# A change to a kernel

A Trainium2 kernel in raw Bass. Each change is traced through the code before it is run; then its result is given, and at the end why.

## The inputs

From the reference program:

~~~python
D_MODEL = 1024
BATCH = 1
SEQ = 128
DEPTH = 2
DEC_BATCH = 1
DEC_SEQ = 128
PAST_LEN = 128
GRID_W = 64
N_EVEN = (DEPTH + 1) // 2
N_ODD = DEPTH // 2
MLA_HEADS = 8
QK_NOPE = 64
QK_ROPE = 32
QK_HEAD = QK_NOPE + QK_ROPE
V_HEAD = 64
Q_LORA = 256
KV_LORA = 128
ROPE_THETA = 10000.0
MLA_WIDTH = MLA_HEADS * V_HEAD
SC_GROUPS = 8
SC_WIDTH = D_MODEL // 2
SC_KERNEL = 3
IN0_WIDTH = Q_LORA + KV_LORA + QK_ROPE + 3 * SC_WIDTH
IN0_SPLITS = (Q_LORA, Q_LORA + KV_LORA, Q_LORA + KV_LORA + QK_ROPE,
              Q_LORA + KV_LORA + QK_ROPE + SC_WIDTH, Q_LORA + KV_LORA + QK_ROPE + 2 * SC_WIDTH)
CONF_KERNEL = 31
D_FF = 2816
N_EXPERTS = 8
TOP_K = 2
D_FF_EXPERT = 3584
Q_BLOCK = 128
EPS = 1e-6
kernel_name = "hybrid_mla_shortconv_conformer_moe_dit_step"
~~~

The reference program's inputs, by name, type and shape:

~~~text
x_prompt: float32 [1, 128, 1024]
x_sample: float32 [1, 128, 1024]
cache_ckv: float32 [1, 1, 128, 128]
cache_kpe: float32 [1, 1, 128, 32]
c: float32 [1, 1024]
c_ctx: float32 [1024]
ada_w: float32 [2, 1024, 6144]
ada_b: float32 [2, 6144]
norm_mix: float32 [2, 1024]
norm_ffn: float32 [2, 1024]
w_in: float32 [1, 1024, 1952]
q_a_norm: float32 [1, 256]
w_qb: float32 [1, 256, 768]
kv_a_norm: float32 [1, 128]
w_kvb: float32 [1, 128, 1024]
q_norm: float32 [1, 96]
k_norm: float32 [1, 96]
w_sc: float32 [1, 3, 512]
w_o: float32 [1, 1024, 1024]
ffn_gu: float32 [1, 1024, 5632]
ffn_down: float32 [1, 2816, 1024]
conv_pw1: float32 [1, 1024, 2048]
conv_pw1_b: float32 [1, 2048]
conv_dw: float32 [1, 31, 1024]
conv_dw_b: float32 [1, 1024]
conv_ln_g: float32 [1, 1024]
conv_ln_b: float32 [1, 1024]
conv_pw2: float32 [1, 1024, 1024]
conv_pw2_b: float32 [1, 1024]
router: float32 [1, 1024, 8]
moe_gu: float32 [1, 8, 1024, 7168]
moe_down: float32 [1, 8, 3584, 1024]
~~~

## The kernel

This version passes the check below. Parts that the changes do not touch are left out, as marked.

~~~python
import concourse.bass as bass
from concourse import mybir
from contextlib import ExitStack
F32 = mybir.dt.float32
F32R = mybir.dt.float32r
I32 = mybir.dt.int32
ALU = mybir.AluOpType
ACT = mybir.ActivationFunctionType
AX = mybir.AxisListType.X
P = 128
D = 1024
KT = D // P
KH = KT // 2
TILES = 2
HEADS, NOPE, ROPE, VH = 8, 64, 32, 64
QK = NOPE + ROPE
# ... lines 17 to 21 left out
D_FF, D_FFE, EXPERTS = 2816, 3584, 8
UNIT = 256
UC = UNIT // P
EPS = 1e-6
SCALE = float(QK) ** -0.5
# ... lines 27 to 31 left out
C_ID, C_BEFORE, C_ONES, C_IOTA = 0, P, 2 * P, 3 * P
# ... lines 33 to 36 left out
C_END = C_SUMB + 2 * P
# ... lines 38 to 56 left out
def plan():
# ... lines 58 to 76 left out
    order.extend([("wo", h, kh) for h in (0, 1) for kh in (0, 1)])
# ... lines 78 to 82 left out
    order.extend([("pw2", h, kh) for h in (0, 1) for kh in (0, 1)])
# ... lines 84 to 86 left out
STREAM = {p: n for n, p in enumerate(ORDER)}
DIRECT = [p for p in ORDER if p[0] == "ada"]
SPLIT = [p for p in ORDER if p[0] != "ada"]
NUM = {p: n for n, p in enumerate(SPLIT)}
DNUM = {p: n for n, p in enumerate(DIRECT)}
N_DENSE = len(ORDER)
N_SPLIT = len(SPLIT)
UNITS_E = D_FFE // UNIT
STREAM_E = ffn_stream(UNITS_E)
NUM_E = {p: n for n, p in enumerate(STREAM_E)}
# ... lines 97 to 102 stand in the diff
def build(nc, t, outs):
    ctx = ExitStack()
    with ctx:
        def sb(name, shape, dt=F32, where=None):
            return (where or ctx).enter_context(nc.sbuf_tensor(name, shape, dt))
        ring = ExitStack()
        raw = sb("raw", [P, RAWS, PIECE], where=ring)
# ... lines 110 to 114 left out
        hidH = sb("hidH", [P, KT, TILES * P], F32R)
        hidL = sb("hidL", [P, KT, TILES * P], F32R)
        gate = sb("gate", [P, TILES, D])
        ph = ExitStack()
        upH = sb("upH", [P, 2, UC, TILES * P], F32R, where=ph)
        upL = sb("upL", [P, 2, UC, TILES * P], F32R, where=ph)
        ph.close()
        ph = ExitStack()
        vTpad = sb("vTpad", [P, SCC, TILES, P + 2], where=ph)
        ph.close()
        sb("up_space", [P, 4 * UC * TILES * P])
        const = sb("const", [P, C_END])
# ... lines 127 to 134 left out
        router_w = sb("router_w", [P, KT, EXPERTS])
        ph = ExitStack()
        z0 = sb("z0", [P, TILES, Z0], where=ph)
        kv_lat = sb("kv_lat", [P, 3, KV_LORA], where=ph)
        kpe_c = sb("kpe_c", [P, ROPE], where=ph)
        kv_gain = sb("kv_gain", [P, KV_LORA], where=ph)
        q_gain = sb("q_gain", [P, QK], where=ph)
        k_gain = sb("k_gain", [P, QK], where=ph)
        vals = sb("vals", [P, 3, HEADS, VH], where=ph)
        qT = sb("qT", [QK, TILES, HEADS, P], where=ph)
        kT = sb("kT", [QK, 3, HEADS, P], where=ph)
        work = sb("work", [P, 3 * HEADS * P], where=ph)
        ph.close()
        ph = ExitStack()
        act = sb("act", [P, 2, TILES, UNIT], where=ph)
        ph.close()
        ph = ExitStack()
        ag = sb("ag", [P, 2, TILES, 512], where=ph)
        uT = sb("uT", [P, KT, TILES, P + 2 * PAD], where=ph)
        sg = sb("sg", [P, UC, TILES, P], where=ph)
        sq = sb("sq", [P, KT, TILES * P], where=ph)
        diag = sb("diag", [P, DIAGS, P], where=ph)
        stat = sb("stat", [P, 2, TILES * P], where=ph)
        pw2_b = sb("pw2_b", [1, D], where=ph)
        ph.close()
# ... lines 160 to 176 stand in the diff
        bank = ctx.enter_context(nc.psum_tensor("bank", [P, 8, 512], F32))
        ident = const[:, C_ID:C_ID + P]
        hid4 = hid[:, :, :].rearrange("p k (t n) -> p k t n", t=TILES)
        xhat = hid[:, :, :].rearrange("p k n -> p (k n)").rearrange("p (t d) -> p t d", t=TILES)
        stage = hid[:, :, :].rearrange("p k n -> p (k n)").rearrange("p (w t n) -> p w t n", w=2, t=TILES)
        gbT = gate[:, :, :].rearrange("p t d -> p (t d)")[:, 0:SCC * TILES * P].rearrange(
# ... lines 183 to 191 left out
        def S(name):
            if name not in sems:
                sems[name] = ctx.enter_context(nc.semaphore(name))
            return sems[name]
# ... lines 196 to 204 left out
        def cat(ap):
            return ap.rearrange("p a b -> p (a b)")
# ... lines 207 to 220 left out
        def width(piece):
# ... lines 222 to 225 left out
            if piece[0] == "win" and piece[1] == 0:
                return KH * Z0
            return PIECE
        def gu_parts(w_gu, ff, u, kh):
            v = w_gu.rearrange("(h k p) n -> h p k n", p=P, k=KH)[kh]
            return v[:, :, u * UNIT:(u + 1) * UNIT], v[:, :, ff + u * UNIT:ff + (u + 1) * UNIT]
        def col_part(w, kh, c0, cw):
            return w.rearrange("(h k p) n -> h p k n", p=P, k=KH)[kh][:, :, c0:c0 + cw]
# ... lines 234 to 237 left out
        def _(sp):
            def load(n, piece):
# ... lines 240 to 248 left out
                if kind in ("ffn", "pw1") and piece[1] != "d":
                    w, ff = (t["ffn_gu"][0], D_FF) if kind == "ffn" else (t["conv_pw1"][0], D)
                    dst = w_slot(raw, slot, (KH, 2, UNIT))
                    g, u = gu_parts(w, ff, piece[2], "ab".index(piece[1]))
                    sp.dma_start(dst[:, :, 0, :], g).then_inc(arrived, 16)
                    sp.dma_start(dst[:, :, 1, :], u).then_inc(arrived, 16)
                    return 32
                if kind == "ffn":
                    dst = w_slot(raw, slot, (UC, D))
                    src = t["ffn_down"][0].rearrange("(u c p) n -> u p c n", p=P, c=UC)[piece[2]]
                elif kind == "ada":
                    (l, c), kh = piece[1], piece[2]
                    dst = w_slot(raw, slot, (KH, 512))
                    src = col_part(t["ada_w"][l], kh, c * 512, 512)
                elif kind == "win":
                    c0, cw = W_CHUNK[piece[1]]
                    dst = w_slot(raw, slot, (KH, cw))
                    src = col_part(t["w_in"][0], piece[2], c0, cw)
                elif kind == "qb":
                    dst = w_slot(raw, slot, (2, HEADS * QK))
                    src = t["w_qb"][0].rearrange("(k p) n -> p k n", p=P)
                elif kind == "kvb":
                    dst = w_slot(raw, slot, (1, D))
                    src = t["w_kvb"][0].rearrange("(k p) n -> p k n", p=P)
                else:
                    w = t["w_o"][0] if kind == "wo" else t["conv_pw2"][0]
                    dst = w_slot(raw, slot, (KH, 512))
                    src = col_part(w, piece[2], piece[1] * 512, 512)
                sp.dma_start(dst, src).then_inc(arrived, 16)
# ... lines 278 to 280 left out
            def expert_load(e, first, i, free):
# ... lines 282 to 285 left out
                if kind == "d":
                    src = t["moe_down"][0].rearrange("e (u c p) n -> e u p c n", p=P, c=UC)
                    sp.dma_start(w_slot(raw, slot, (UC, D)), src[bass.ds(e, 1), u]).then_inc(arrived, 16)
                else:
                    kh = "ab".index(kind)
                    v = t["moe_gu"][0].rearrange("e (h k p) n -> e h p k n", p=P, k=KH)[bass.ds(e, 1), kh]
                    dst = w_slot(raw, slot, (KH, 2, UNIT))
                    c0 = u * UNIT
                    sp.dma_start(dst[:, :, 0, :], v[:, :, :, c0:c0 + UNIT]).then_inc(arrived, 16)
                    sp.dma_start(dst[:, :, 1, :], v[:, :, :, D_FFE + c0:D_FFE + c0 + UNIT]).then_inc(arrived, 16)
            def experts(passes):
# ... lines 297 to 308 left out
                with sp.Fori(1 if lead else 0, EXPERTS) as e:
                    for i in range(PER_E):
                        expert_load(e, first, i,
                                    lambda: sp.wait_ge(S("piece_used"), e * PER_E + (split + i - RAWS + 1)))
# ... lines 313 to 327 left out
        def expert_value(first, i):
# ... lines 329 to 331 left out
            passes = (first - N_DENSE) // (EXPERTS * PER_E)
            return slot_total(slot) + passes * EXPERTS * per + within, per
        @block.gpsimd
        def _(pool):
# ... lines 336 to 341 left out
            def gate_bias(i):
                l, c0 = i // 2, (2 if i % 2 == 0 else 5) * D
                src = t["ada_b"][l:l + 1, c0:c0 + D].partition_broadcast(P)
# ... lines 345 to 348 left out
                for tt in range(TILES):
                    pool.dma_start(gate[:, tt, :], src).then_inc(S("gate_bias"), 16)
# ... lines 351 to 366 left out
        def _(a):
            st = Steps(a)
            a.dma_start(const[:, :], t["table"]).then_inc(S("const_in"), 16)
# ... lines 370 to 379 left out
            for name, src in rows.items():
                a.dma_start(prow[ROWS[name]:ROWS[name] + src.shape[0], 0, :], src).then_inc(S("rows_in"), 16)
            a.dma_start(prow[0:96, 1, :], t["ada_b"].rearrange("l (r f) -> (l r) f", f=P)).then_inc(S("rows_in"), 16)
            for half in range(2):
                src = t["conv_dw"][0].rearrange("j (r f) -> (j r) f", f=P)[half * 124:(half + 1) * 124, :]
                a.dma_start(prow[0:124, 2 + half, :], src).then_inc(S("rows_in"), 16)
# ... lines 386 to 394 left out
            def high_part(n, w=PIECE):
# ... lines 396 to 399 left out
                a.activation(high[:, n % SPLITS, 0:w], raw[:, m % RAWS, 0:w], ACT.Copy).then_inc(S("high_ready"), 1)
# ... lines 401 to 457 left out
            def head_transposes_out(i):
                dst = qT[:, i] if i < 2 else kT[:, i - 2]
# ... lines 460 to 463 left out
            def values_out(i):
                b0 = (4, 0, 2)[i]
                a.wait_ge(S("heads_in"), 3 + i)
                src = cat(bank[:, b0:b0 + 2, :]).rearrange("p (h d) -> p h d", h=HEADS)[:, :, NOPE:]
# ... lines 468 to 524 left out
            for u in range(n_units):
# ... lines 526 to 534 left out
                for v in ([u - 1] if u >= 1 else []) + ([u] if u + 1 == n_units else []):
# ... lines 536 to 538 left out
                    src = bank[:, 6, :].rearrange("p (t c n) -> p c t n", t=TILES, c=UC)
                    st.mark(a.activation(upH[:, v % 2].rearrange("p c (t n) -> p c t n", t=TILES), src, ACT.Copy),
# ... lines 541 to 544 left out
            def glu_gate(u):
# ... lines 546 to 548 left out
                for c in range(UC):
                    k = u * UC + c
                    src = bank[:, 4:6, (UC + c) * P:(UC + c + 1) * P]
                    st.mark(a.activation(sg[:, c], src, ACT.Sigmoid,
# ... lines 553 to 562 left out
            for u in range(4):
# ... lines 564 to 568 left out
                for tt in range(TILES):
                    st.mark(a.activation(ag[:, u % 2, tt, :], bank[:, 2 * (u % 2) + tt, :], ACT.Copy), "ag_ready")
# ... lines 571 to 575 left out
            for k in range(DVE_TILES, KT):
                for j in range(TAPS):
# ... lines 578 to 580 left out
                    st.mark(a.activation(diag[:, i % DIAGS, :], ident, ACT.Copy,
# ... lines 582 to 598 left out
            for tt in range(TILES):
                st.mark(a.activation(hidH[:, :, tt * P:(tt + 1) * P], hid4[:, :, tt, :], ACT.Copy), "hid_high")
            named("pw2", 1, 1)
            def first_expert(kind, u):
# ... lines 603 to 606 left out
                a.activation(high[:, m % SPLITS, :], raw[:, n % RAWS, :], ACT.Copy).then_inc(S("high_ready"), 1)
# ... lines 608 to 611 left out
            first_expert("a", 1)
            for tt in range(TILES):
                a.wait_ge(S("tok_T"), tt + 1)
                st.mark(a.activation(tokH[:, tt, :], cat(bank[:, 2 * tt:2 * tt + 2, :]), ACT.Copy), "tok_high")
            a.wait_ge(S("top2_diff"), 1)
            st.mark(a.activation(small[:, 2:4], small[:, 0:2], ACT.Exp), "top2_exp")
# ... lines 618 to 632 stand in the diff
                    value, per = expert_value(first, i)
                    a.wait_ge(S(f"raw_in{n % RAWS}"), e * per + value)
                    a.wait_ge(S("piece_used"), e * PER_E + (m - SPLITS + 1))
                    a.activation(high[:, m % SPLITS, :], raw[:, n % RAWS, :], ACT.Copy).then_inc(S("high_ready"), 1)
                def silu(e, u):
                    a.wait_ge(S("piece_used"), e * PER_E + (split + NUM_E[("b", u)] + 1))
                    a.activation(eact[:, u % 2, :], bank[:, u % 2, 0:UNIT], ACT.Silu).then_inc(S("e_silu"), 1)
                def act_high(e, w):
                    a.wait_ge(S("e_T"), e * UNITS_E + (ge * UNITS_E + w + 1))
                    if w >= 2:
                        a.wait_ge(S("piece_used"), e * PER_E + (split + NUM_E[("d", w - 2)] + 1))
                    a.activation(upH[:, w % 2, :, 0:P], bank[:, 2 + w % 2, 0:UNIT].rearrange(
                        "p (c n) -> p c n", c=UC), ACT.Copy).then_inc(S("e_high"), 1)
                def parts(e, i0, i1, last=True):
                    for i in range(i0, i1):
                        if i < PER_E:
# ... lines 649 to 670 stand in the diff
                            S("out_high"), 1)
                    if not last:
                        parts(e, PER_E + LEAD - 1, PER_E + LEAD, last)
                        silu(e + 1, 0)
# ... lines 675 to 687 stand in the diff
            with a.If(most > 1):
                experts(N_DENSE + EXPERTS * PER_E, N_SPLIT + EXPERTS * PER_E, 1)
        @block.vector
        def _(v):
            st = Steps(v)
# ... lines 693 to 698 left out
            def mean_square(i):
                v.wait_ge(S("sum_sq"), 2 * i + 2)
                st.do(v.tensor_scalar(small[:, 0:2], small[:, 16:18], 1.0 / D, EPS, ALU.mult, ALU.add), "ms_ready")
# ... lines 702 to 706 left out
            def gain_scale(i):
# ... lines 708 to 710 left out
                st.do(v.scalar_tensor_tensor(aff[:, :, :], mod[:, l, 2 * w + 1], 1.0, g, ALU.add, ALU.mult),
                      "aff_ready")
            def modulate_context(i):
                l, w = i // 2, i % 2
                v.wait_ge(S("xhat_T"), i + 1)
                for k in range(KT):
                    st.mark(v.tensor_scalar(hid4[:, k, 0, :], bank[:, k // 4, (k % 4) * P:(k % 4 + 1) * P],
                                            aff[:, k, 0:1], mod[:, l, 2 * w, k, 0:1], ALU.mult, ALU.add),
                            "hid_ctx" if k == KT - 1 else "hid_parts")
            def hidden_low(high_count):
                for tt in range(TILES):
                    v.wait_ge(S("hid_high"), high_count + tt + 1)
                    st.mark(v.tensor_tensor(hidL[:, :, tt * P:(tt + 1) * P], hid4[:, :, tt, :],
                                            hidH[:, :, tt * P:(tt + 1) * P].bitcast(F32), ALU.subtract), "hid_low")
# ... lines 725 to 732 left out
            def mod_out(chunk, b):
                l, c = chunk
                v.wait_ge(S("ada_summed"), ada_n[0])
                dst = mod[:, l, {0: 0, 1: 1, 3: 2, 4: 3}[c // 2], (c % 2) * 4:(c % 2) * 4 + 4, :]
                bias = ada_bT[:, l * 48 + c * 4:l * 48 + c * 4 + 4].unsqueeze(2).to_broadcast([P, 4, 2])
                st.do(v.tensor_tensor(dst, bank[:, b, 0:8].rearrange("p (k c) -> p k c", c=2), bias, ALU.add),
                      "ada_out")
            def gate_out(chunk, b):
                c0 = (chunk[1] % 2) * 512
# ... lines 742 to 744 left out
                for tt in range(TILES):
                    dst = gate[:, tt, c0:c0 + 512]
                    st.do(v.tensor_tensor(dst, bank[:, b + tt, :], dst, ALU.add), "ada_out")
            def residual():
                for tt in range(TILES):
                    st.mark(v.tensor_tensor(xhat[:, tt, :], cat(bank[:, 2 + 2 * tt:4 + 2 * tt, :]), gate[:, tt, :],
                                            ALU.mult), "res_part")
                for tt in range(TILES):
                    v.wait_ge(S("res_part"), st.n["res_part"] - 1 + tt)
                    st.mark(v.tensor_tensor(x[:, tt, :], x[:, tt, :], xhat[:, tt, :], ALU.add), "residual")
# ... lines 755 to 761 left out
            for j, chunk in enumerate(ADA_FIRST):
# ... lines 763 to 809 left out
            def heads_in(i):
                dst = heads_raw[:, i % 2]
                if i >= 2:
                    v.wait_ge(S("heads_T"), 2 * (i - 1))
                if i < 2:
# ... lines 815 to 818 left out
                    src = bank[:, 2 * i:2 * i + 2, 0:4 * QK]
                    st.do(v.tensor_copy(dst.rearrange("p (a h) d -> p a (h d)", a=2), src), "heads_in")
                else:
# ... lines 822 to 827 left out
                    src = cat(bank[:, b0:b0 + 2, :]).rearrange("p (h d) -> p h d", h=HEADS)[:, :, 0:NOPE]
# ... lines 829 to 909 left out
            for c in range(SCC):
                for j in range(3):
                    w = par[:, ROWS["w_sc"] + j * SCC + c:ROWS["w_sc"] + j * SCC + c + 1]
                    src = vTpad[:, c, :, j:j + P]
                    dst = hid4[:, 4 + c, :, :]
# ... lines 915 to 953 left out
            for u in range(n_units):
# ... lines 955 to 967 left out
                for w in ([u - 1] if u >= 1 else []) + ([u] if u + 1 == n_units else []):
                    v.wait_ge(S("ffn_high"), w + 1)
                    src = bank[:, 6, :].rearrange("p (t c n) -> p c t n", t=TILES, c=UC)
# ... lines 971 to 995 left out
            def conv_taps(ks, j0, j1):
                for j in range(j0, j1):
                    for k in ks:
                        dst = hid4[:, k, :, :]
                        src = uT[:, k, :, j:j + P]
# ... lines 1001 to 1044 left out
            st.do(v.tensor_scalar(stat[:, 0, :], bank[:, 1, 0:TILES * P], 1.0 / D, EPS, ALU.mult, ALU.add), "ln_part")
# ... lines 1046 to 1072 left out
            iota8 = const[:, C_IOTA:C_IOTA + EXPERTS].unsqueeze(1).to_broadcast([P, TILES, EXPERTS])
            def wide(c0):
                return small[:, c0:c0 + TILES].unsqueeze(2).to_broadcast([P, TILES, EXPERTS])
            def first_of_max(logits, c_max, c_idx, out):
                st.do(v.tensor_reduce(small[:, c_max:c_max + TILES], r(logits), AX, ALU.max), "route_part")
                st.do(v.tensor_tensor(r(EQ), r(logits), wide(c_max), ALU.is_equal), "route_part")
                st.do(v.scalar_tensor_tensor(r(EQ), r(EQ), -float(EXPERTS), iota8, ALU.mult, ALU.add), "route_part")
                st.do(v.tensor_reduce(small[:, c_idx:c_idx + TILES], r(EQ), AX, ALU.min), "route_part")
                st.do(v.tensor_scalar(small[:, c_idx:c_idx + TILES], small[:, c_idx:c_idx + TILES],
                                      float(EXPERTS), None, ALU.add), "route_part")
                st.do(v.tensor_tensor(r(out), iota8, wide(c_idx), ALU.is_equal), "route_part")
            v.wait_ge(S("logits"), 1)
            st.do(v.tensor_copy(r(LG), bank[:, 6, 0:TILES * EXPERTS].rearrange("p (t e) -> p t e", t=TILES)),
                  "route_part")
            first_of_max(LG, 8, 12, MASK1)
            st.do(v.scalar_tensor_tensor(r(LG2), r(MASK1), -3.0e38, r(LG), ALU.mult, ALU.add), "route_part")
            first_of_max(LG2, 10, 12, MASK2)
            st.do(v.tensor_tensor(small[:, 0:2], small[:, 10:12], small[:, 8:10], ALU.subtract), "top2_diff")
            st.do(v.tensor_tensor(r(M), r(MASK1), r(MASK2), ALU.add), "chosen")
            v.wait_ge(S("top2_exp"), 1)
            st.do(v.tensor_scalar(small[:, 4:6], small[:, 2:4], 1.0, None, ALU.add), "route_part")
# ... lines 1094 to 1097 left out
            st.do(v.tensor_tensor(r(G), r(MASK1), r(MASK2), ALU.add), "route_part")
            st.do(v.tensor_copy(route[:, 0:EXPERTS, 2:4].rearrange("p e t -> p t e"), r(G)), "route_part")
# ... lines 1100 to 1102 left out
            pos = bank[:, 6, 0:TILES * EXPERTS].rearrange("p (t e) -> p t e", t=TILES)
            st.do(v.scalar_tensor_tensor(r(POS), pos, 1.0, r(M), ALU.add, ALU.mult), "route_part")
            st.do(v.tensor_scalar(route[:, 0:EXPERTS, 0:2].rearrange("p e t -> p t e"), r(POS), -1.0, None, ALU.add),
                  "route_part")
            st.do(v.tensor_reduce(small[:, 14:15], bank[:, 6, 16:16 + EXPERTS], AX, ALU.max), "route_part")
            st.do(v.tensor_copy(flag[0:1, 0:1], small[0:1, 14:15]), "flag_ready")
            def tokens_low():
                for tt in range(TILES):
                    v.wait_ge(S("tok_high"), tt + 1)
                    st.mark(v.tensor_tensor(tokL[:, tt, :], cat(bank[:, 2 * tt:2 * tt + 2, :]),
                                            tokH[:, tt, :].bitcast(F32), ALU.subtract), "tok_low")
                v.wait_ge(S("tok_T"), TILES)
                v.wait_ge(S("logits"), 1)
                st.do(v.memset(xhat[:, :, :], 0.0), "y_part")
            def experts(first, split, passes):
                ge = passes * EXPERTS
# ... lines 1119 to 1135 stand in the diff
                    v.wait_ge(S("high_ready"), e * PER_E + (m + 1))
                    v.tensor_tensor(low[:, n % RAWS, :], raw[:, n % RAWS, :],
                                    high[:, m % SPLITS, :].bitcast(F32), ALU.subtract).then_inc(S("low_ready"), 1)
                def up(e, u):
                    v.wait_ge(S("e_silu"), e * UNITS_E + (ge * UNITS_E + u + 1))
                    v.tensor_tensor(eact[:, u % 2, :], eact[:, u % 2, :], bank[:, u % 2, UNIT:2 * UNIT],
                                    ALU.mult).then_inc(S("e_act"), 1)
                def act_low(e, w):
                    v.wait_ge(S("e_high"), e * UNITS_E + (ge * UNITS_E + w + 1))
                    v.tensor_tensor(upL[:, w % 2, :, 0:P],
                                    bank[:, 2 + w % 2, 0:UNIT].rearrange("p (c n) -> p c n", c=UC),
                                    upH[:, w % 2, :, 0:P].bitcast(F32), ALU.subtract).then_inc(S("e_low"), 1)
                def parts(e, i0, i1, last=True):
                    for i in range(i0, i1):
                        if i < PER_E:
# ... lines 1151 to 1162 stand in the diff
                    act_low(e, UNITS_E - 1)
                    parts(e, PER_E + 2, PER_E + LEAD - 1, last)
                    v.tensor_copy(gcol[:, :], route[:, bass.ds(e, 1), :].rearrange("p a b -> p (a b)")
                                  ).then_inc(S("gcol_ready"), 1)
                    for h in range(2):
                        v.wait_ge(S("out_high"), e * 2 + (2 * ge + h + 1))
                        v.tensor_tensor(outL[:, h * 512:(h + 1) * 512], bank[:, 4 + h, :],
                                        outH[:, h * 512:(h + 1) * 512].bitcast(F32), ALU.subtract).then_inc(
                                            S("out_low"), 1)
                    if not last:
                        parts(e, PER_E + LEAD - 1, PER_E + LEAD, last)
                        up(e + 1, 0)
                    v.wait_ge(S("gcol_ready"), e + (ge + 1))
                    for tt in range(TILES):
                        for h in range(2):
                            i = 2 * tt + h
                            ys = xhat[:, tt, h * 512:(h + 1) * 512]
                            v.wait_ge(S("scattered"), e * 4 + (4 * ge + i + 1))
                            v.scalar_tensor_tensor(ys, bank[:, 4 + i, :], gcol[:, 2 + tt:3 + tt], ys, ALU.mult,
                                                   ALU.add).then_inc(S("y_part"), 1)
                    v.wait_ge(S("y_part"), e * 4 + (4 * ge + 5))
                pick_of(0)
                if passes:
                    parts(0, 0, LEAD)
                else:
                    tokens_low()
# ... lines 1189 to 1197 stand in the diff
                experts(N_DENSE + EXPERTS * PER_E, N_SPLIT + EXPERTS * PER_E, 1)
            for tt in range(TILES):
                st.do(v.tensor_tensor(xhat[:, tt, :], xhat[:, tt, :], gate[:, tt, :], ALU.mult), "y_gated")
                st.do(v.tensor_tensor(x[:, tt, :], x[:, tt, :], xhat[:, tt, :], ALU.add),
                      "y_ready" if tt == 1 else "y_gated")
        @block.tensor
        def _(pe):
# ... lines 1205 to 1207 left out
            def mm3(out, xh, xl, wh, wl, start, stop):
                pe.matmul(out, xh, wh, start=start, stop=False)
                pe.matmul(out, xh, wl, start=False, stop=False)
                return pe.matmul(out, xl, wh, start=False, stop=stop)
            ada_n, ada_outs = [0], [0]
            def ada_rows(chunk, b):
                for kh in range(2):
                    m = STREAM[("ada", chunk, kh)]
                    pe.wait_ge(S(f"raw_in{m % RAWS}"), arrived_value(m))
                    for k in range(KH):
                        last = pe.matmul(bank[32 * k:32 * k + 32, b, :], cond[:, kh * KH + k, :],
                                         w_slot(raw, m % RAWS, (KH, 512))[:, k, :], start=kh == 0, stop=kh == 1)
# ... lines 1220 to 1224 left out
            def mod_sum(b):
                ada_n[0] += 1
                pe.wait_ge(S("ada4_ready"), ada_n[0])
                for k in range(4):
                    last = pe.matmul(bank[:, b, 2 * k:2 * k + 2], ada4[:, k * P:(k + 1) * P],
                                     const[:, C_SUM2:C_SUM2 + 2], start=True, stop=True)
                st.mark(last, "ada_summed")
                ada_outs[0] += 1
            def gate_sum(b):
                ada_n[0] += 1
                pe.wait_ge(S("ada4_ready"), ada_n[0])
                for tt in range(TILES):
                    last = pe.matmul(bank[:, b + tt, :], const[:, C_SUMB + tt * P:C_SUMB + (tt + 1) * P],
# ... lines 1238 to 1240 left out
            def transpose_x(i):
                pe.wait_ge(S("xhat_ready"), 2 * i + 2)
                for tt in range(TILES):
                    for k in range(KT):
                        last = pe.transpose(bank[:, 2 * tt + k // 4, (k % 4) * P:(k % 4 + 1) * P],
                                            xhat[:, tt, k * P:(k + 1) * P], ident)
                st.mark(last, "xhat_T")
            def linear(pieces, cw, out_bank):
                for kh, piece in enumerate(pieces):
                    n = NUM[piece]
                    taken(n)
                    for k in range(KH):
                        kk = kh * KH + k
                        for tt in range(TILES):
                            sl = slice(tt * P, (tt + 1) * P)
                            last = mm3(bank[:, out_bank(tt), 0:cw], hidH[:, kk, sl], hidL[:, kk, sl],
                                       w_slot(high, n % SPLITS, (KH, cw))[:, k, :],
                                       w_slot(low, low_slot(n), (KH, cw))[:, k, :], kk == 0, kk == KT - 1)
# ... lines 1259 to 1262 left out
            pe.transpose(bank[:, 7, 0:NROWS], prow[0:NROWS, 0, :], ident[0:NROWS, 0:NROWS])
            pe.transpose(bank[:, 6, 0:96], prow[0:96, 1, :], ident[0:96, 0:96])
            for half in range(2):
                last = pe.transpose(bank[:, 6, 96 + half * 124:96 + (half + 1) * 124], prow[0:124, 2 + half, :],
                                    ident[0:124, 0:124])
# ... lines 1268 to 1271 left out
            for j, chunk in enumerate(ADA_FIRST):
# ... lines 1273 to 1382 left out
            for h in range(HEADS):
                for j, src in enumerate((2, 1)):
                    c0 = (h % 2) * 256 + j * P
# ... lines 1386 to 1388 left out
            def prob_T(g):
# ... lines 1390 to 1392 left out
                for m in range(4):
                    if g < 2:
                        src = prob_c[:, 4 * g + m, :]
                    else:
                        hh, j = divmod(4 * (g - 2) + m, 2)
                        src = prob_l[:, hh, j * P:(j + 1) * P]
# ... lines 1399 to 1451 left out
            def gate_up(u, kh, n):
                taken(n)
                for k in range(KH):
                    kk = kh * KH + k
                    for tt in range(TILES):
                        sl = slice(tt * P, (tt + 1) * P)
                        last = mm3(bank[:, tt, :], hidH[:, kk, sl], hidL[:, kk, sl],
                                   w_slot(high, n % SPLITS, (KH, 512))[:, k, :],
                                   w_slot(low, low_slot(n), (KH, 512))[:, k, :], kk == 0, kk == KT - 1)
                last.then_inc(S("piece_used"), 1)
# ... lines 1462 to 1515 left out
            for u in range(4):
                if u >= 2:
                    pe.wait_ge(S("ag_ready"), TILES * (u - 1))
                for kh in range(2):
                    n = NUM[("pw1", "ab"[kh], u)]
                    taken(n)
                    for k in range(KH):
                        kk = kh * KH + k
# ... lines 1524 to 1576 left out
            for k in range(KT):
                last = pe.matmul(bank[:, 0, 0:TILES * P], const[:, C_ONES:C_ONES + P], hid[:, k, :],
# ... lines 1579 to 1581 left out
            for k in range(KT):
                last = pe.matmul(bank[:, 1, 0:TILES * P], const[:, C_ONES:C_ONES + P], sq[:, k, :],
# ... lines 1584 to 1587 left out
            for tt in range(TILES):
                for h in range(2):
                    pe.matmul(bank[:, 2 + 2 * tt + h, :], const[0:1, C_ONES:C_ONES + P],
                              pw2_b[0:1, h * 512:(h + 1) * 512], start=True, stop=False)
            pe.wait_ge(S("hid_low"), 12)
            for h in range(2):
                for kh in range(2):
                    n = NUM[("pw2", h, kh)]
                    taken(n)
                    for k in range(KH):
                        kk = kh * KH + k
                        for tt in range(TILES):
                            sl = slice(tt * P, (tt + 1) * P)
                            last = mm3(bank[:, 2 + 2 * tt + h, :], hidH[:, kk, sl], hidL[:, kk, sl],
                                       w_slot(high, n % SPLITS, (KH, 512))[:, k, :],
                                       w_slot(low, low_slot(n), (KH, 512))[:, k, :], False, kk == KT - 1)
# ... lines 1604 to 1612 left out
            for tt in range(TILES):
                for k in range(KT):
                    last = pe.matmul(bank[:, 6, tt * EXPERTS:(tt + 1) * EXPERTS], hid[:, k, tt * P:(tt + 1) * P],
                                     router_w[:, k, :], start=k == 0, stop=k == KT - 1)
            st.mark(last, "logits")
            for tt in range(TILES):
                for k in range(KT):
                    last = pe.transpose(bank[:, 2 * tt + k // 4, (k % 4) * P:(k % 4 + 1) * P],
                                        hid[:, k, tt * P:(tt + 1) * P], ident)
# ... lines 1622 to 1624 left out
            before = const[:, C_BEFORE:C_BEFORE + P]
            ones = const[:, C_ONES:C_ONES + P]
            pe.matmul(bank[:, 6, 0:EXPERTS], before, rt[:, M, 0], start=True, stop=True)
            pe.matmul(bank[:, 6, EXPERTS:2 * EXPERTS], ones, rt[:, M, 0], start=True, stop=False)
            pe.matmul(bank[:, 6, EXPERTS:2 * EXPERTS], before, rt[:, M, 1], start=False, stop=True)
            pe.matmul(bank[:, 6, 2 * EXPERTS:3 * EXPERTS], ones, rt[:, M, 0], start=True, stop=False)
            st.mark(pe.matmul(bank[:, 6, 2 * EXPERTS:3 * EXPERTS], ones, rt[:, M, 1], start=False, stop=True),
                    "slots")
            ada_read()
            gate_sum(4)
            pe.wait_ge(S("flag_ready"), 1)
# ... lines 1636 to 1669 stand in the diff
                        pe.wait_ge(S("e_low"), e * UNITS_E + (ge * UNITS_E + u - 1))
                    for c in range(UC):
                        last = pe.transpose(bank[:, 2 + u % 2, c * P:(c + 1) * P],
                                            eact[:, u % 2, c * P:(c + 1) * P], ident)
                    last.then_inc(S("e_T"), 1)
                def e_down(e, u):
                    m = split + NUM_E[("d", u)]
                    ready(e, m)
                    pe.wait_ge(S("e_low"), e * UNITS_E + (ge * UNITS_E + u + 1))
                    for c in range(UC):
                        for h in range(2):
                            last = mm3(bank[:, 4 + h, :], upH[:, u % 2, c, 0:P], upL[:, u % 2, c, 0:P],
                                       w_slot(high, m % SPLITS, (UC, D))[:, c, h * 512:(h + 1) * 512],
# ... lines 1683 to 1726 stand in the diff
                experts(N_DENSE + EXPERTS * PER_E, N_SPLIT + EXPERTS * PER_E, 1)
NAMES = ["x_prompt", "x_sample", "cache_ckv", "cache_kpe", "c", "c_ctx", "ada_w", "ada_b", "norm_mix", "norm_ffn",
         "w_in", "q_a_norm", "w_qb", "kv_a_norm", "w_kvb", "q_norm", "k_norm", "w_sc", "w_o", "ffn_gu", "ffn_down",
         "conv_pw1", "conv_pw1_b", "conv_dw", "conv_dw_b", "conv_ln_g", "conv_ln_b", "conv_pw2", "conv_pw2_b",
         "router", "moe_gu", "moe_down"]
def constants():
# ... lines 1733 to 1738 left out
    c[:, C_IOTA:C_IOTA + P] = i[None, :]
# ... lines 1740 to 1742 left out
    for axis, pos in enumerate((i // grid_w, i % grid_w)):
# ... lines 1744 to 1754 left out
def kernel(**inputs):
# ... lines 1756 to 1763 left out
    outs = [nc.dram_tensor(f"out{i}", s, F32, kind="ExternalOutput").ap() for i, s in enumerate(shapes)]
# ... lines 1765 to 1767 left out
~~~

## The check

Each version is built for the chip and then run in the instruction-level simulator with its race detector on. The run must end, and the outputs must be finite and agree with the reference within bounds. A version can fail by a data race, a semaphore race, a deadlock, NaN or inf, wrong values, a read of memory that it has not written, or a refusal by the build. The simulator fills memory that was never written with NaN and refuses most reads of bytes that still belong to an earlier tile.

## Change 1, to the kernel above

~~~diff
--- before.py
+++ after.py
@@ -97,6 +97,7 @@
 PER_E = len(STREAM_E)
 assert PER_E % RAWS == 0 and PER_E % SPLITS == 0
 LEAD = 6
+PAIR = 2
 def ahead(u):
     return 3 * u + 4 if u else LEAD
 W_CHUNK = {0: (0, Z0), 1: (Z0, SC), 2: (Z0 + SC, SC), 3: (Z0 + 2 * SC, SC)}
@@ -160,17 +161,15 @@
         ph = ExitStack()
         tokH = sb("tokH", [P, TILES, D], F32R, where=ph)
         tokL = sb("tokL", [P, TILES, D], F32R, where=ph)
-        slotH = sb("slotH", [P, KT, P], F32R, where=ph)
-        slotL = sb("slotL", [P, KT, P], F32R, where=ph)
         outH = sb("outH", [P, D], F32R, where=ph)
         outL = sb("outL", [P, D], F32R, where=ph)
         eact = sb("eact", [P, 2, UNIT], where=ph)
-        pick = sb("pick", [P, TILES, P], where=ph)
-        pickR = sb("pickR", [P, TILES, P], F32R, where=ph)
-        backR = sb("backR", [P, TILES, P], F32R, where=ph)
+        pick = sb("pick", [P, TILES, PAIR * P], where=ph)
+        pickR = sb("pickR", [P, TILES, PAIR * P], F32R, where=ph)
+        backR = sb("backR", [P, PAIR, TILES, P], F32R, where=ph)
         route = sb("route", [P, EXPERTS, 4], where=ph)
         rt = sb("rt", [P, 16, TILES, EXPERTS], where=ph)
-        ecol = sb("ecol", [P, 4], where=ph)
+        ecol = sb("ecol", [P, PAIR, 4], where=ph)
         gcol = sb("gcol", [P, 4], where=ph)
         flag = sb("flag", [1, 1], I32, where=ph)
         ph.close()
@@ -618,15 +617,14 @@
             def experts(first, split, passes):
                 ge = passes * EXPERTS
                 def picked(e):
-                    a.wait_ge(S("pick_ready"), e + (ge + 1))
-                    a.activation(pickR[:, :, :], pick[:, :, :], ACT.Copy).then_inc(S("pickR_ready"), 1)
-                def gather_out(e):
-                    for part, dst in enumerate((slotH, slotL)):
-                        for kh in range(2):
-                            i = 2 * part + kh
-                            a.wait_ge(S("gathered"), e * 4 + (4 * ge + i + 1))
-                            a.activation(cat(dst[:, kh * KH:(kh + 1) * KH, :]), bank[:, (6, 0)[part] + kh, :],
-                                         ACT.Copy).then_inc(S("slot_ready"), 1)
+                    a.wait_ge(S("pick_ready"), e + (ge + PAIR))
+                    a.activation(pickR[:, :, :], pick[:, :, :], ACT.Copy).then_inc(S("pickR_ready"), PAIR)
+                def gather_out(e, part):
+                    dst = (hidH, hidL)[part]
+                    for q in range(4):
+                        a.wait_ge(S("gathered"), e * 4 + (4 * ge + 4 * part + q + 1))
+                        a.activation(cat(dst[:, 2 * q:2 * q + 2, :]), bank[:, (6, 7, 0, 1)[q], :],
+                                     ACT.Copy).then_inc(S("slot_ready"), 1)
                 def part(e, kind, u):
                     i = NUM_E[(kind, u)]
                     n, m = first + i, split + i
@@ -649,22 +647,25 @@
                             part(e, *STREAM_E[i])
                         elif not last:
                             part(e + 1, *STREAM_E[i - PER_E])
-                def body(e, last):
+                def body(e, which, last):
                     for u in range(1, UNITS_E):
                         parts(e, ahead(u - 1), ahead(u), last)
                         silu(e, u)
                         act_high(e, u - 1)
-                        if u == 5:
-                            a.wait_ge(S("back_T"), e + (ge + 1))
-                            a.activation(cat(backR[:, :, :]), bank[:, 6, 0:TILES * P], ACT.Copy).then_inc(
-                                S("back_ready"), 1)
-                        if u == 7 and not last:
+                        if u == 5 and which == 0:
+                            a.wait_ge(S("back_T"), e + (ge + PAIR))
+                            a.activation(backR[:, :, :, :].rearrange("p w t n -> p (w t n)"), bank[:, 6, :],
+                                         ACT.Copy).then_inc(S("back_ready"), PAIR)
+                        if u == 7 and which == 1 and not last:
                             picked(e + 1)
                     parts(e, ahead(UNITS_E - 1), PER_E + 2, last)
                     act_high(e, UNITS_E - 1)
-                    if not last:
-                        gather_out(e + 1)
-                    parts(e, PER_E + 2, PER_E + LEAD - 1, last)
+                    if which == 1 and not last:
+                        gather_out(e + 1, 0)
+                    parts(e, PER_E + 2, PER_E + LEAD - 2, last)
+                    if which == 1 and not last:
+                        gather_out(e + 1, 1)
+                    parts(e, PER_E + LEAD - 2, PER_E + LEAD - 1, last)
                     for h in range(2):
                         a.wait_ge(S("piece_used"), e * PER_E + (split + PER_E))
                         a.activation(outH[:, h * 512:(h + 1) * 512], bank[:, 4 + h, :], ACT.Copy).then_inc(
@@ -675,13 +676,16 @@
                 if passes:
                     parts(0, 0, LEAD)
                 picked(0)
-                gather_out(0)
+                gather_out(0, 0)
+                gather_out(0, 1)
                 if not passes:
                     parts(0, 3, LEAD)
                 silu(0, 0)
-                with a.Fori(0, EXPERTS - 1) as e:
-                    body(e, False)
-                body(EXPERTS - 1, True)
+                with a.Fori(0, EXPERTS - PAIR - 1, PAIR) as e:
+                    body(e, 0, False)
+                    body(e + 1, 1, False)
+                body(EXPERTS - 2, 0, False)
+                body(EXPERTS - 1, 1, True)
             experts(N_DENSE, N_SPLIT, 0)
             a.wait_ge(S("flag_ready"), 1)
             most = a.value_load(flag[0:1, 0:1], min_val=0, max_val=TILES * P)
@@ -1119,17 +1123,18 @@
                 def pick_of(e):
                     def count(m):
                         return e * 3 + (3 * ge + m)
-                    v.tensor_copy(ecol[:, :], route[:, bass.ds(e, 1), :].rearrange("p a b -> p (a b)")
-                                  ).then_inc(S("ecol_ready"), 1)
+                    v.tensor_copy(ecol[:, :, :], route[:, bass.ds(e, PAIR), :]).then_inc(S("ecol_ready"), 1)
                     v.wait_ge(S("ecol_ready"), count(1))
-                    v.tensor_scalar(ecol[:, 0:2], ecol[:, 0:2], -float(passes * P), None, ALU.add).then_inc(
-                        S("ecol_ready"), 1)
-                    v.wait_ge(S("ecol_ready"), count(2))
-                    v.tensor_scalar(pick[:, 0, :], const[:, C_IOTA:C_IOTA + P], ecol[:, 0:1], None,
-                                    ALU.is_equal).then_inc(S("ecol_ready"), 1)
-                    v.tensor_scalar(pick[:, 1, :], const[:, C_IOTA:C_IOTA + P], ecol[:, 1:2], None,
-                                    ALU.is_equal).then_inc(S("pick_ready"), 1)
-                    v.wait_ge(S("pick_ready"), e + (ge + 1))
+                    v.tensor_scalar(ecol[:, :, 0:2], ecol[:, :, 0:2], -float(passes * P), None, ALU.add).then_inc(
+                        S("ecol_ready"), 2)
+                    v.wait_ge(S("ecol_ready"), count(3))
+                    for w in range(PAIR):
+                        for tt in range(TILES):
+                            last = w == PAIR - 1 and tt == TILES - 1
+                            v.tensor_scalar(pick[:, tt, w * P:(w + 1) * P], const[:, C_IOTA:C_IOTA + P],
+                                            ecol[:, w, tt:tt + 1], None, ALU.is_equal).then_inc(
+                                                S("pick_ready" if last else "ecol_ready"), PAIR if last else 1)
+                    v.wait_ge(S("pick_ready"), e + (ge + PAIR))
                 def part(e, kind, u):
                     i = NUM_E[(kind, u)]
                     n, m = first + i, split + i
@@ -1151,12 +1156,12 @@
                             part(e, *STREAM_E[i])
                         elif not last:
                             part(e + 1, *STREAM_E[i - PER_E])
-                def body(e, last):
+                def body(e, which, last):
                     for u in range(1, UNITS_E):
                         parts(e, ahead(u - 1), ahead(u), last)
                         up(e, u)
                         act_low(e, u - 1)
-                        if u == 5 and not last:
+                        if u == 5 and which == 1 and not last:
                             v.wait_ge(S("back_T"), e + (ge + 1))
                             pick_of(e + 1)
                     parts(e, ahead(UNITS_E - 1), PER_E + 2, last)
@@ -1189,9 +1194,11 @@
                     gate_out(ADA_GATE[3][1], 4)
                     parts(0, 3, LEAD)
                 up(0, 0)
-                with v.Fori(0, EXPERTS - 1) as e:
-                    body(e, False)
-                body(EXPERTS - 1, True)
+                with v.Fori(0, EXPERTS - PAIR - 1, PAIR) as e:
+                    body(e, 0, False)
+                    body(e + 1, 1, False)
+                body(EXPERTS - 2, 0, False)
+                body(EXPERTS - 1, 1, True)
             experts(N_DENSE, N_SPLIT, 0)
             most = v.value_load(flag[0:1, 0:1], min_val=0, max_val=TILES * P)
             with v.If(most > 1):
@@ -1636,34 +1643,38 @@
             pe.wait_ge(S("ada4_ready"), ada_n[0])
             def experts(first, split, passes):
                 ge = passes * EXPERTS
-                def gather(e):
-                    pe.wait_ge(S("pickR_ready"), e + (ge + 1))
-                    for part, src in enumerate((tokH, tokL)):
+                def gather(e, part):
+                    src = (tokH, tokL)[part]
+                    if part:
+                        pe.wait_ge(S("tok_low"), TILES)
+                    else:
+                        pe.wait_ge(S("pickR_ready"), e + (ge + PAIR))
+                    for q in range(4):
                         if part:
-                            pe.wait_ge(S("tok_low"), TILES)
-                        for kh in range(2):
-                            for k in range(KH):
-                                kk = kh * KH + k
-                                for tt in range(TILES):
-                                    last = pe.matmul(bank[:, (6, 0)[part] + kh, k * P:(k + 1) * P],
-                                                     src[:, tt, kk * P:(kk + 1) * P], pickR[:, tt, :],
-                                                     start=tt == 0, stop=tt == TILES - 1)
-                            last.then_inc(S("gathered"), 1)
+                            pe.wait_ge(S("slot_ready"), e * 4 + (4 * ge + q + 1))
+                        for k in range(2):
+                            kk = 2 * q + k
+                            for tt in range(TILES):
+                                last = pe.matmul(bank[:, (6, 7, 0, 1)[q], k * PAIR * P:(k + 1) * PAIR * P],
+                                                 src[:, tt, kk * P:(kk + 1) * P], pickR[:, tt, :],
+                                                 start=tt == 0, stop=tt == TILES - 1)
+                        last.then_inc(S("gathered"), 1)
                 def ready(e, m):
                     pe.wait_ge(S("low_ready"), e * PER_E + (m + 1))
-                def gate_up(e, u):
+                def gate_up(e, u, which):
                     for kh, kind in enumerate("ab"):
                         m = split + NUM_E[(kind, u)]
                         ready(e, m)
                         for k in range(KH):
                             kk = kh * KH + k
-                            last = mm3(bank[:, u % 2, :], slotH[:, kk, :], slotL[:, kk, :],
+                            last = mm3(bank[:, u % 2, :], hidH[:, kk, which * P:(which + 1) * P], hidL[:, kk, which * P:(which + 1) * P],
                                        w_slot(high, m % SPLITS, (KH, 512))[:, k, :],
                                        w_slot(low, low_slot(m), (KH, 512))[:, k, :], kk == 0, kk == KT - 1)
                         last.then_inc(S("piece_used"), 1)
-                def gate_up_first(e):
-                    pe.wait_ge(S("slot_ready"), e * 4 + (4 * ge + 4))
-                    gate_up(e, 0)
+                def gate_up_first(e, which):
+                    if not which:
+                        pe.wait_ge(S("slot_ready"), e * 4 + (4 * ge + 4 * PAIR))
+                    gate_up(e, 0, which)
                 def e_T(e, u):
                     pe.wait_ge(S("e_act"), e * UNITS_E + (ge * UNITS_E + u + 1))
                     if u >= 2:
@@ -1683,44 +1694,51 @@
                                        w_slot(low, low_slot(m), (UC, D))[:, c, h * 512:(h + 1) * 512],
                                        u == 0 and c == 0, u == UNITS_E - 1 and c == UC - 1)
                     last.then_inc(S("piece_used"), 1)
-                def body(e, last_expert):
+                def body(e, which, last_expert):
                     for u in range(1, UNITS_E):
-                        gate_up(e, u)
+                        gate_up(e, u, which)
                         e_T(e, u - 1)
                         if u == 2:
                             pe.wait_ge(S("y_part"), e * 4 + (4 * ge + 1))
                         if u >= 2:
                             e_down(e, u - 2)
-                        if u == 3:
-                            for tt in range(TILES):
-                                last = pe.transpose(bank[:, 6, tt * P:(tt + 1) * P], pick[:, tt, :], ident)
-                            last.then_inc(S("back_T"), 1)
+                        if u == 3 and not which:
+                            for w in range(PAIR):
+                                for tt in range(TILES):
+                                    c0 = (w * TILES + tt) * P
+                                    last = pe.transpose(bank[:, 6, c0:c0 + P], pick[:, tt, w * P:(w + 1) * P], ident)
+                            last.then_inc(S("back_T"), PAIR)
                     e_T(e, UNITS_E - 1)
-                    if not last_expert:
-                        pe.wait_ge(S("back_ready"), e + (ge + 1))
-                        gather(e + 1)
+                    if which and not last_expert:
+                        gather(e + 1, 0)
                     e_down(e, UNITS_E - 2)
+                    if which and not last_expert:
+                        gather(e + 1, 1)
                     e_down(e, UNITS_E - 1)
                     if not last_expert:
-                        gate_up_first(e + 1)
-                    pe.wait_ge(S("back_ready"), e + (ge + 1))
+                        gate_up_first(e + 1, 1 - which)
+                    if not which:
+                        pe.wait_ge(S("back_ready"), e + (ge + PAIR))
                     pe.wait_ge(S("out_low"), e * 2 + (2 * ge + 2))
                     for tt in range(TILES):
                         for h in range(2):
                             b = 4 + 2 * tt + h
-                            pe.matmul(bank[:, b, :], backR[:, tt, :], outH[:, h * 512:(h + 1) * 512],
+                            pe.matmul(bank[:, b, :], backR[:, which, tt, :], outH[:, h * 512:(h + 1) * 512],
                                       start=True, stop=False)
-                            pe.matmul(bank[:, b, :], backR[:, tt, :], outL[:, h * 512:(h + 1) * 512],
+                            pe.matmul(bank[:, b, :], backR[:, which, tt, :], outL[:, h * 512:(h + 1) * 512],
                                       start=False, stop=True).then_inc(S("scattered"), 1)
                 if passes:
                     pe.wait_ge(S("y_part"), 4 * ge + 1)
-                gather(0)
+                gather(0, 0)
+                gather(0, 1)
                 if not passes:
                     ada_read()
-                gate_up_first(0)
-                with pe.Fori(0, EXPERTS - 1) as e:
-                    body(e, False)
-                body(EXPERTS - 1, True)
+                gate_up_first(0, 0)
+                with pe.Fori(0, EXPERTS - PAIR - 1, PAIR) as e:
+                    body(e, 0, False)
+                    body(e + 1, 1, False)
+                body(EXPERTS - 2, 0, False)
+                body(EXPERTS - 1, 1, True)
             experts(N_DENSE, N_SPLIT, 0)
             most = pe.value_load(flag[0:1, 0:1], min_val=0, max_val=TILES * P)
             with pe.If(most > 1):
~~~

### Trace

1. Hunks in diff order.
 - `PAIR = 2` is added.
 - Buffers: `slotH`/`slotL` go. `pick` and `pickR` widen to 256 columns, `backR` gains a pair index, and `ecol` becomes [P, 2, 4].
 - ACT: `picked` steps by PAIR. `gather_out(e, part)` copies banks (6, 7, 0, 1) to `hidH`/`hidL`. Body and loop go by pairs.
 - DVE: `pick_of` builds two experts. Body and loop go by pairs.
 - PE: `gather(e, part)` uses banks 6, 7, 0, 1 for both parts. `gate_up` reads `hidH`/`hidL`. Back transposes fill bank 6, waits move, and the loop goes by pairs.

2. Space per partition. `slotH` and `slotL` free 8 KiB. `pick`, `pickR` and `backR` add 1 KiB each, and `ecol` adds 16 bytes. The phase shrinks, so no sum is needed.

3. Loop trips. `Fori(0, EXPERTS - PAIR - 1, PAIR)` is (0, 5, 2), giving e = 0, 2, 4 with bodies 0 to 5. Bodies 6 and 7 follow. `sp.Fori(…, EXPERTS)` over experts shows an exclusive end. All eight experts run once, with `which` equal to parity.

4. Pick counts.
 - `ecol_ready` gains 1 + 2 + 3 = 6 per pair, and `e * 3` advances 6 for e += 2. `count(1)` and `count(3)` are met by the first and second increments.
 - `pick_ready` rises by 2, and the wait is `e + ge + 2`: 2, 4, 6, 8.
 - `pickR_ready`, `back_T` and `back_ready` also step by 2. DVE at odd e waits `back_T >= e + 1`: for e = 1 that is 2, reached in pair 0. These close.

5. Layout. Bank q holds two k blocks of 256 columns, with k = 2q and 2q+1. `cat(dst[:, 2q:2q+2, :])` is 512 wide and matches it. `hidH[:, kk, which*P:…]` then selects the expert. Each matmul output is 256 fp32 columns inside one bank, and the two tt accumulations finish before the next column group opens. The four back transposes fill 4 × 128 = 512 columns in the order (w, tt), which `backR`'s rearrange follows.

6. Who last used `hidH`/`hidL`? pw2 read them on PE, earlier in PE order. ACT overwrites only after `gathered`, incremented by a later matmul. The Trainium skill's TensorE page says matmuls complete in program order. For later pairs, gather(e+1, 0) comes after gate_up(e, 13), so the same increment covers those reads. Closed.

7. Could ACT and PE deadlock at the pair boundary? PE issues gather(·, 0), e_down 12, gather(·, 1), e_down 13, gate_up_first. gather 1 needs `slot_ready` from gather_out 0, which ACT issues after part 43. ACT then runs parts 44 and 45, needing `45 - SPLITS` and `46 - SPLITS` pieces used, while PE can reach 42 before gate_up_first. That needs SPLITS of at least 4. SPLITS is on a left-out line, but the second pass's `parts(0, 0, LEAD)` before `gather_out` asks for at least 6 to progress. No deadlock is shown.

8. Banks 0 and 1 in steady state. At odd e, gather(e+1, 0) follows e_T(e, 13), which waited `e_act` for unit 13, so DVE has read banks 0 and 1. Part 1 on the same banks waits `slot_ready` per q. gate_up_first waits e*4 + 8 with even e, after every ACT copy. Closed for pairs 1 to 3.

9. Banks 6 and 7 in steady state. The scatter of expert e−1 is read by DVE, and `y_part >= e*4+1` at u == 2 orders that before back_T at u == 3 and before gather. The ACT read of bank 6 is covered by the even body's `back_ready` wait before its scatter. Closed.

10. First trip, gather(0, 0). The old code wrote banks 6 and 7 in part 0, and wrote 0 and 1 only after `pe.wait_ge(S("tok_low"), TILES)`. The new part 0 takes the `else` branch, `pe.wait_ge(S("pickR_ready"), e + (ge + PAIR))`, then writes banks 6, 7, 0, 1. What do banks 0 and 1 hold then? PE transposed the tokens into `bank[:, 2 * tt + k // 4, …]`: tt = 0 is in banks 0 and 1, tt = 1 in banks 2 and 3. Two readers exist: ACT's `tokH` copy, and DVE's `tokens_low`, which subtracts `tokH` from `cat(bank[:, 2 * tt:2 * tt + 2, :])`.

11. Does `pickR_ready >= 2` cover both readers? ACT makes the `tokH` copies before `picked(0)` in its strict FIFO queue, so that reader precedes. On DVE the printed order is `pick_of(0)`, then, with passes = 0, `tokens_low()`. `pick_ready` comes from the last tensor_scalar of `pick_of`, ahead of `tokens_low`. So the chain pick_ready → picked → pickR_ready → gather carries no information about DVE's bank 0 and 1 read.

12. Does any other PE wait cover it? `flag_ready` is marked before DVE enters `experts`. The `ada4_ready` wait belongs to `gate_sum(4)`, whose result DVE takes by `gate_out(…, 4)` beside the expert start; its producer is on left-out lines, but the old code still needed its own `tok_low` wait after it. In gather(0, 0), q = 2 and 3 have no `slot_ready` wait, since that is under `if part:`. The `tok_low` wait now comes only at gather(0, 1), after banks 0 and 1 were overwritten.

13. Consequence. PE matmuls with start=True write banks 0 and 1 while DVE's `tokens_low(0)` reads them, with nothing ordering the two. The Trainium skill's PSUM page calls a TensorE write and a VectorE read of one bank × quadrant at once a collision, and says the hardware does not arbitrate. Late reads would also give a wrong `tokL`. The missing edge exists on every schedule.

14. Weighing. Counts, layouts, loop trips and steady-state bank reuse close; SPLITS leaves a small residue. The first gather's writes of banks 0 and 1 against DVE's token read lack any wait, and they come in the first expert pair, before any possible later trouble. The forecast is a data race reported there.

Verdict before the run: it fails with a data race (chance of passing: 5 in 100).

### Result

The version failed with a data race.

~~~text
PsumBankConflict: PSUM bank conflict (core 0): PE WRITE(bank) and the earlier DVE READ(bank) both use PSUM bank 0, partitions 0-31, and nothing orders them: the earlier instruction is DVE instruction #524 and engine PE is only synchronized with DVE instructions through #523.
Prior Instruction I-5673 : DVE TensorTensor wait:S[tok_high]>=1 out=[dt.float32r@tokL_set:[[2048, 128], [1, 1024]]] in=[dt.float32@bank_set:[[4096, 128], [1, 1024]], dt.float32@tokH_set:[[2048, 128], [1, 1024]]] op=AluOpType.subtract  update:S[tok_low]++1
Current Instruction I-10098 :  PE Matmult out=[dt.float32@bank_set:[[4096, 128], [1, 256]]] in=[dt.float32r@pickR_set:[[512, 128], [1, 256]], dt.float32r@tokH_set+512:[[2048, 128], [1, 128]]] start_tensor_calc=True stop_tensor_calc=False tile_size=(128, 128) tile_position=(0, 0) 
~~~

## Trying a fix

Steps 10 to 13 found this fault. DVE #524 is I-5673, the first `tokL` subtraction. PE's I-10098, a `gather(0, 0)` matmul writing bank 0, knows DVE only through #523, consistent with `pick_ready` preceding it. Part 0 needs the `tok_low` wait too.

~~~diff
--- before.py
+++ after.py
@@ -1646,8 +1646,7 @@
                 def gather(e, part):
                     src = (tokH, tokL)[part]
-                    if part:
+                    if not part:
+                        pe.wait_ge(S("pickR_ready"), e + (ge + PAIR))
                         pe.wait_ge(S("tok_low"), TILES)
-                    else:
-                        pe.wait_ge(S("pickR_ready"), e + (ge + PAIR))
                     for q in range(4):
                         if part:
~~~

`tok_low` reaches 2 only after both token reads, so the first writes of banks 0 and 1 follow them, and part 1 stays covered by PE order. `tokens_low` needs only `tok_high`, `tok_T` and `logits`, all supplied before this gather, so no wait cycle appears. Later pairs find the count met. No space changes. The remaining risk is a hidden fault in the longer pair schedule or on left-out lines; the printed counts and bank reuse close. Chance of passing: 87 in 100.

The patched version passed the check.

The run confirms that the `tok_low` wait orders both token reads before part 0 and brings no deadlock; the patched version was not run on a chip. The patch cures the race but orders more than needed: `q` = 0 and 1 write banks 6 and 7, which `tokens_low` does not read, so their overlap with it is given up. By the printed code the wait could stand at `q == 2` in part 0 instead.

## Why change 1 failed

The rule that decides the case is in the Trainium skill's PSUM page: a TensorE write and a VectorE read of one bank and quadrant need ordering. By that page an overlap on a chip raises PSUM_COLLISION and corrupts reads; a later read would take gathered data as tokens. Before the change, part 0 wrote banks 6 and 7 only, and part 1 reached banks 0 and 1 after its `tok_low` wait.

The trace in hindsight. The forecast was right. Steps 10 to 12 decided it. Step 12 set `ada4_ready` aside partly by inference, its producer being left out; the message confirms that it gives no order here. Step 7 rested on SPLITS, which is not printed; its bounds of 4 and 6 recount correctly from parts 44 and 45 and from LEAD = 6. The patched version passes with the same part schedule, which settles that deadlock doubt in the simulator. The trace named no second fault, and the passing run shows none.

To carry over. When a change moves a PSUM write to other banks or to an earlier phase, list every other engine that still reads or writes those banks and check that the awaited semaphore is incremented by those accesses or after them, not only by an earlier instruction of the same engine.
